# A change to a kernel

A Trainium2 kernel in raw Bass. Each change is traced through the code before it is run; then its result is given, and at the end why.

## The inputs

From the reference program:

~~~python
D_MODEL = 1024
BATCH = 1
SEQ = 256
DEPTH = 1
CHUNK = 64
GLA_HEADS = 4
GLA_DK = 64
GLA_DV = 128
GLA_GATE_RANK = 16
GLA_TAU = 16.0
ATT_HEADS = 8
ATT_DH = 64
IDX_HEADS = 8
IDX_DH = 32
TOPK_MAX = 256
Q_BLOCK = CHUNK
REL_BUCKETS = 32
REL_MAX_DIST = 128
N_GROUPS = 4
EXPERTS_PER_GROUP = 8
N_EXPERTS = N_GROUPS * EXPERTS_PER_GROUP
EXPERT_TOPK = 2
D_EXPERT = 128
EPS = 1e-6
GLA_QK_W = GLA_HEADS * GLA_DK
GLA_V_W = GLA_HEADS * GLA_DV
ATT_W = ATT_HEADS * ATT_DH
IDX_Q_W = IDX_HEADS * IDX_DH
SPLITS = (GLA_QK_W, GLA_QK_W, GLA_V_W, GLA_V_W, GLA_GATE_RANK, ATT_W, ATT_W, ATT_W, IDX_Q_W, IDX_DH, IDX_HEADS, D_MODEL, D_MODEL)
D_IN = 2 * GLA_QK_W + 2 * GLA_V_W + GLA_GATE_RANK + 3 * ATT_W + IDX_Q_W + IDX_DH + IDX_HEADS + 2 * D_MODEL
HEAD_DIM = 64
N_HEADS_FOX = 8
N_HEADS_DIL = 8
D_FOX = N_HEADS_FOX * HEAD_DIM
D_DIL = N_HEADS_DIL * HEAD_DIM
D_MIX = D_FOX + D_DIL
D_PROJ = 3 * D_FOX + 3 * D_DIL + N_HEADS_FOX
BLOCK = 128
ROPE_THETA = 10000.0
NEG = -1e30
def setup_inputs(seed=0):
    out = dict(first_inputs(seed))
    for name, value in second_inputs(seed + 1).items():
        if name != "x":
            out[name + "_2"] = value
    return out
def setup_inputs(seed=0):
    import zlib
    import numpy as np
    out = dict(_drawn_inputs(seed))
    spreads = {}
    factors = {'g_gla': 3.052,
     'g_q': 8.0,
     'g_k': 4.145,
     'b_re': 8.0,
     'q_norm_fox_2': 4.034,
     'q_norm_dil_2': 3.678,
     'k_norm_dil_2': 3.412,
     'out_norm_fox_2': 10.774,
     'out_norm_dil_2': 11.099,
     'b_router_group_2': 15.439,
     'b_router_expert_2': 27.009,
     'norm_ffn_2': 5.396}
    for name, (base, spread) in spreads.items():
        noise = np.random.default_rng([zlib.crc32(name.encode()), seed]).standard_normal(out[name].shape)
        drawn = base * np.exp(spread * noise) if base else spread * noise
        out[name] = jnp.asarray(drawn.astype(out[name].dtype))
    for name, factor in factors.items():
        out[name] = (out[name] * factor).astype(out[name].dtype)
    return out
~~~

## The kernel

This version passes the check below. Parts that the changes do not touch are left out, as marked.

~~~python
from contextlib import ExitStack
import numpy as np
import concourse.bass as bass
from concourse import mybir
F32 = mybir.dt.float32
I32 = mybir.dt.int32
ALU = mybir.AluOpType
ACT = mybir.ActivationFunctionType
AX = mybir.AxisListType
P = 128
T, D = 256, 1024
TT = T // P
# ... lines 13 to 20 left out
NE, NG, EPG = 32, 4, 8
NR_COLS = NG + NE
F1, F2 = 128, 512
EPS = 1e-6
NEG = -1e30
PICKED = -3e38
NEVER = 3e38
SLOTS = 32
NOWHERE = 4 * T
EG = 4
NGRP = NE // EG
RING = 6
SLOT = 4096
QA, KA, VA, RA, AL, QB, KB, VB, QI, KI, WI, GA, GB = (
    0, 256, 512, 1024, 1536, 1552, 2064, 2576, 3088, 3344, 3376, 3384, 4408)
R_MIX, R_FFN, R_MIX2, R_FFN2, R_OFOX, R_ODIL, R_GLA, R_GQ, R_GK, R_FQ, R_FK = (
    0, 8, 16, 24, 32, 36, 40, 41, 42, 43, 44)
NROWS = 45
C_ID, C_AFTER, C_BEFORE, C_ONES, C_UPTO, C_IOTA, C_CHUNK, C_COS, C_SIN, C_TOK, C_FOLD, C_ADM = (
# ... lines 40 to 45 left out
def shape_constants():
    c = np.zeros((P, NCONST1), np.float32)
    i, j = np.arange(P)[:, None], np.arange(P)[None, :]
    c[:, C_ID:C_ID + P] = i == j
    c[:, C_AFTER:C_AFTER + P] = (i > j) & (i // CHUNK == j // CHUNK)
# ... lines 51 to 57 stand in the diff
    inv = (1.0 / np.power(np.float32(10000.0), np.arange(0, DH, 2, dtype=np.float32) / np.float32(DH))).astype(np.float32)
    t, s = np.arange(T)[:, None], np.arange(T)[None, :]
    ang = np.arange(T, dtype=np.float32)[:, None] * inv[None, :]
    def tiles(a):
        return a.reshape(TT, P, -1).transpose(1, 0, 2).reshape(P, -1)
    c[:, C_COS:C_COS + TT * 32] = tiles(np.cos(ang))
    c[:, C_SIN:C_SIN + TT * 32] = tiles(np.sin(ang))
    c[:, C_ADM:C_ADM + TT * T] = tiles(np.where(s < (t // CHUNK + 1) * CHUNK, 0.0, NEG))
    c2 = np.zeros((P, NCONST2), np.float32)
# ... lines 67 to 82 left out
def program(nc, a, out):
    with ExitStack() as ctx:
# ... lines 85 to 90 left out
        x_sb = xx[:, 0:TT * D].rearrange("p (t d) -> p t d", t=TT)
        xnT = xx[:, TT * D:SLOT].rearrange("p (k t) -> p k t", k=KD)
# ... lines 93 to 96 left out
        b_route = sb("b_route", [P, 2, NR_COLS])
# ... lines 98 to 101 left out
        posm = sb("posm", [P, TT, NE + 2 * EG])
# ... lines 103 to 167 left out
        junk = kb3(12, TT, D)
        lg = kb(20, TT * NR_COLS).rearrange("p (t n) -> p t n", t=TT)
        sel = kb(21, TT * NE).rearrange("p (t n) -> p t n", t=TT)
        route_g = kb(22, TT * 2 * 16).rearrange("p (t i n) -> p t i n", t=TT, i=2)
        route_e = kb(23, TT * 2 * 40).rearrange("p (t i n) -> p t i n", t=TT, i=2)
        route_m = kb(24, TT * 2 * 8).rearrange("p (t i n) -> p t i n", t=TT, i=2)
        route_t = kb(25, TT * NG).rearrange("p (t n) -> p t n", t=TT)
        rows = kb(72, P)
        ps = ctx.enter_context(nc.psum_tensor("ps", [P, 8 * 512], F32))
        def bank(b, n=512, o=0):
            return ps[:, b * 512 + o:b * 512 + o + n]
# ... lines 179 to 195 left out
        s_dve = sem("dve_step")
# ... lines 197 to 205 left out
        s_sq = sem("norm_sums")
        s_ms = sem("means")
        s_rt = sem("roots")
        s_xs = sem("norm_scaled")
        s_rs = sem("norm_factors")
        s_ntp = sem("norm_transposed")
# ... lines 212 to 255 left out
        s_fo = sem("forget_product_out")
# ... lines 257 to 265 left out
        s_xn = sem("residual_added")
# ... lines 267 to 274 left out
        s_rl = sem("router_logits")
        s_rexp_in = sem("router_exp_in")
        s_rexp = sem("router_exp")
        s_sel = sem("routed")
        s_cnt = sem("expert_counts")
        s_pos = sem("route_positions")
# ... lines 281 to 306 left out
        ident = const[:, C_ID:C_ID + P]
        ones = const[:, C_ONES:C_ONES + P]
# ... lines 309 to 343 left out
        def _(sp):
            sp.dma_start(const[:, C_ID:C_ID + P], a["shape_const"][:, C_ID:C_ID + P]).then_inc(s_id, 16)
            for tt in range(TT):
                sp.dma_start(x_sb[:, tt, :], a["x"][0][tt * P:(tt + 1) * P, :]).then_inc((s_x, s_x1)[tt], 16)
# ... lines 348 to 436 left out
            sp.wait_ge(s_pos, 2)
# ... lines 438 to 448 left out
                sp.reg_load(rounds[1], nround[0:1, 1:2])
                sp.reg_mov(first[1], 0)
            for n in range(2):
# ... lines 452 to 459 stand in the diff
        x_rstd = stat[:, 174:176]
        m8 = stat[:, 112:120]
        m16 = stat[:, 112:128].rearrange("p (t n) -> p t n", t=TT)
# ... lines 463 to 496 left out
        for b, (wg, we, bg, be) in enumerate((("w_rg", "w_re", "b_rg", "b_re"),
# ... lines 498 to 508 left out
            SMALL.append((b_route[:, b, 0:NG], a[bg][0].partition_broadcast(P)))
            SMALL.append((b_route[:, b, NG:], eb.partition_broadcast(P)))
        SMALL.append((w_fa[:, :, 0:AH], a["w_in_2"][0][:, 6 * 512:].rearrange("(p k) n -> p k n", p=P)))
        SMALL.append((b_fa[:, :], a["b_forget_2"][0].partition_broadcast(P)))
        SMALL.append((g_dil[:, 0, :], a["q_norm_dil_2"][0].partition_broadcast(P)))
        SMALL.append((g_dil[:, 1, :], a["k_norm_dil_2"][0].partition_broadcast(P)))
        N_SMALL = 16 * len(SMALL)
        NTP0 = (0, 4, 12, 16)
# ... lines 517 to 522 stand in the diff
            elif m % 2 == 1:
                eng.wait_ge(s_xn, 2 * (m - 1) + 2 * tt + 2)
            else:
                eng.wait_ge(s_fin_a, tt + 1)
                eng.wait_ge(s_fin_d, tt + 1)
        @block.gpsimd
        def _(pool):
# ... lines 530 to 539 left out
            for tt in range(TT):
                nk = P * (tt + 1)
                pool.wait_ge(s_mask, tt + 1)
                pool.tensor_tensor(bm[tt], bm[tt], pick_mask[:, tt:tt + 1, 0:nk].broadcast_to([P, AH, nk]),
                                   ALU.add).then_inc(s_bm, 1)
# ... lines 545 to 598 left out
        def _(act):
            act.dma_start(gcol[:, 0:KD], a["g_mix"][0].rearrange("(p k) -> p k", p=P)).then_inc(s_gain, 16)
            def root(n):
                act.wait_ge(s_ms, n)
                act.activation(st_r, st_a, ACT.Sqrt).then_inc(s_rt, 1)
            def warm_root(i):
                act.activation(warm[:, 1 + i:2 + i], warm[:, 0:1], ACT.Sqrt)
            def out_sums(i, tt, normalised):
                act.wait_ge(s_on, normalised)
                act.activation(junk_o[i][:, tt, :], o_tm[i][:, tt, :], ACT.Square,
                               accum_out=st_a[:, 2 * i + tt:2 * i + tt + 1]).then_inc(s_osq, 1)
# ... lines 610 to 614 left out
            def both_attentions():
                for i in range(8 + 1):
                    if i < 8:
                        tt, m = PAIRS[i]
                        nk = NKV[tt]
                        for e in range(2):
# ... lines 621 to 623 left out
                            act.activation(p, p, ACT.Exp, scale=-1.0, bias=negmax[:, c:c + 1],
                                           accum_out=rsum[:, c:c + 1]).then_inc(s_fex, 1)
                    if i >= 1:
# ... lines 627 to 631 left out
                        act.activation(two(f_probT[w % 2], nw), two(bank(0), nw), ACT.Copy).then_inc(s_fpT, 1)
                    if i < 8:
                        for e in range(2):
# ... lines 635 to 637 left out
                            act.activation(p, p, ACT.Exp, scale=-1.0, bias=d_negmax[:, c:c + 1],
                                           accum_out=d_rsum[:, c:c + 1]).then_inc(s_dex, 1)
# ... lines 640 to 642 left out
            def norm(m, row):
# ... lines 644 to 648 left out
                def squares():
                    for tt in range(TT):
                        x_ready(act, m, tt)
                        act.activation((junk if m == 0 else junk2)[:, tt, :], x_sb[:, tt, :], ACT.Square,
                                       accum_out=st_a[:, tt:tt + 1]).then_inc(s_sq, 1)
                if m == 0:
                    squares()
                    root(ROOTS["x0"])
                act.wait_ge(s_gain, 16)
                for k in (4, 5, 6, 7) if m == 0 else (0, 1, 4, 5):
                    act.wait_ge(s_ntp, NTP0[m] + k // 2 + 1)
                    act.activation((x_T if m == 0 else xnT)[:, k, :], bank(norm_bank(m) + k // 2, T, (k % 2) * T), ACT.Copy,
                                   scale=gcol[:, row + k:row + k + 1]).then_inc(s_nev_a, 1)
                if m > 0:
                    squares()
                    root(ROOTS[f"x{m}"])
# ... lines 665 to 679 stand in the diff
                if m == 1:
                    for tt in range(TT):
                        act.wait_ge(s_xs, 3 + tt)
                        act.dma_start(xs_dram[tt * P:(tt + 1) * P, :], xs[:, tt, :]).then_inc(s_xd, 16)
            def sparse_attention():
                for i in range(8 + 1):
                    if i < 8:
                        tt, m = PAIRS[i]
                        nk = NKV[tt]
                        for e in range(2):
# ... lines 690 to 692 left out
                            act.activation(p, p, ACT.Exp, scale=-1.0, bias=negmax[:, c:c + 1],
                                           accum_out=rsum[:, c:c + 1]).then_inc(s_ex, 1)
                    if i >= 1:
# ... lines 696 to 699 left out
                        act.activation(two(probT, nw), two(bank(2 * (i % 2)), nw), ACT.Copy).then_inc(s_pT, 1)
            def moe(b):
# ... lines 702 to 706 left out
                def group(n, half):
# ... lines 708 to 710 left out
                    act.activation(pick_T[half], bank(5, T), ACT.Copy).then_inc(s_pkT[0], 1)
                    act.wait_ge(s_ht[0], n1)
                    act.activation(hid[:, 0, :], bank(4, P), ACT.Copy).then_inc(s_hid[0], 1)
                    act.wait_ge(s_y[0], n1)
                    act.activation(y_sb[:, 0:512], bank(4), ACT.Copy).then_inc(s_ysb_a[0], 1)
                def group2(n):
                    for j in range(EG):
                        u1 = act.snap(n * EG + (j + 1))
                        gate(u1, j)
                        if j == 0:
                            act.wait_ge(s_ptp[1], act.snap(n + 1))
                            act.wait_ge(s_scat, act.snap(n * EG + 2))
                            act.activation(pick_T2[:, 0:2 * T], bank(4), ACT.Copy).then_inc(s_pkT[1], 1)
# ... lines 724 to 732 left out
                if b == 0:
                    for tt in range(TT):
                        act.wait_ge(s_last, 2 * tt + 1)
                        act.activation(x_sb[:, tt, 0:512], bank(2 * tt), ACT.Copy).then_inc(s_fin_a, 1)
                else:
                    for n in range(2):
                        act.wait_ge(s_last, 5 + 2 * n)
                        act.activation(x_quarter(2 * n), bank_quarter(2 * n), ACT.Copy).then_inc(s_fin_a, 1)
# ... lines 741 to 745 left out
            act.activation(q_tm[:, 0, :], bank(2), ACT.Copy, scale=x_rstd[:, 0:1]).then_inc(s_pev_a, 1)
# ... lines 747 to 751 left out
            act.activation(idx_tm[:, 0, 384:400], bank(6, GRANK, 296), ACT.Copy).then_inc(s_itm, 1)
            act.wait_ge(s_itp, 1)
            act.activation(qiT, tiles4(6, 2), ACT.Copy).then_inc(s_pev_a, 1)
            for n, dst in ((CH_KB, k_tm), (CH_VB, v_tm)):
                act.wait_ge(s_proj, n + 1)
                act.activation(dst[:, 0, :], bank(2 * (n % 2)), ACT.Copy).then_inc(s_pev_a, 1)
# ... lines 758 to 766 left out
            act.activation(qaT, tiles4(0, 2), ACT.Copy, scale=GDK ** -0.5).then_inc(s_pev_a, 1)
# ... lines 768 to 774 left out
            act.dma_start(scratch.rearrange("h (c i) n -> (h c) i n", i=AH),
                          rel_row[:, :].unsqueeze(1).broadcast_to([P, AH, 512])).then_inc(s_rel_dram, 16)
            act.wait_ge(s_proj, CH_VA + 1)
            act.activation(va[:, 0, :], bank(2), ACT.Copy).then_inc(s_pev_a, 1)
# ... lines 779 to 784 left out
            for n in range(3):
# ... lines 786 to 788 left out
                if n == 0:
                    act.wait_ge(s_go, 1)
                    for i in range(2):
                        act.activation(og.rearrange("p t (n i e) -> p t n i e", n=2, i=2)[:, :, :, i],
                                       bank(6 + i).rearrange("p (t n e) -> p t n e", t=TT, n=2),
                                       ACT.Copy).then_inc(s_gog, 1)
                    root(ROOTS["gla"])
                if n == 1:
                    act.wait_ge(s_gtp, 1)
                    act.activation(gla_T, tiles4(4), ACT.Copy, scale=gcol[:, R_GLA:R_GLA + 1]).then_inc(s_gT, 1)
            act.wait_ge(s_mask, 2)
            act.wait_ge(s_htp, 1)
            act.activation(qT, tiles4(4), ACT.Copy, scale=gcol[:, R_GQ:R_GQ + 1]).then_inc(s_hT_a, 1)
            sparse_attention()
            act.wait_ge(s_otp, 1)
            act.activation(att_T, tiles4(4), ACT.Copy).then_inc(s_oT, 1)
# ... lines 805 to 807 left out
            act.wait_ge(s_rexp_in, 1)
            act.activation(lg, lg, ACT.Exp).then_inc(s_rexp, 1)
            moe(0)
# ... lines 811 to 817 stand in the diff
                if n == 0:
                    act.wait_ge(s_fz, 2)
                    act.activation(f_l, f_z, ACT.Abs).then_inc(s_fe, 1)
# ... lines 821 to 824 left out
                if n == 1:
                    act.wait_ge(s_fc, 1)
                    act.wait_ge(s_clr, 64)
                    for p0, e in ((96, 0), (32, 1)):
                        act.activation(aug_l2[p0:p0 + AH, e],
                                       bank(4, T)[p0:p0 + AH].unsqueeze(1).broadcast_to([AH, AH // 2, T]),
                                       ACT.Copy).then_inc(s_aug, 1)
# ... lines 832 to 841 left out
            act.activation(q2T, tiles4(4), ACT.Copy).then_inc(s_hT_a, 1)
            act.wait_ge(s_proj, CH_BG + 6)
            act.activation(v2_tm[:, 0, :], bank(2), ACT.Copy, scale=x_rstd[:, 0:1]).then_inc(s_pev_a, 1)
# ... lines 845 to 856 left out
            act.activation(lg, lg, ACT.Exp).then_inc(s_rexp, 1)
            moe(1)
        @block.vector
        def _(dve):
            done = [0]
            def step(ins):
                done[0] += 1
                ins.then_inc(s_dve, 1)
                dve.wait_ge(s_dve, done[0])
            def note(ins):
                done[0] += 1
                ins.then_inc(s_dve, 1)
            def rstd(name, n, width):
                dve.tensor_scalar(st_a, st_a, 4.0 / width, 4 * EPS, ALU.mult, ALU.add).then_inc(s_ms, 1)
                dve.wait_ge(s_rt, ROOTS[name])
                dve.wait_ge(s_ms, ROOTS[name])
                step(dve.reciprocal(st_y, st_r))
                step(dve.tensor_tensor(st_z, st_a, st_y, ALU.mult))
                step(dve.scalar_tensor_tensor(out=st_z, in0=st_z, scalar=-1.0, in1=st_y, op0=ALU.mult, op1=ALU.mult))
                step(dve.scalar_tensor_tensor(out=st_y, in0=st_z, scalar=3.0, in1=st_y, op0=ALU.add, op1=ALU.mult))
            def norm(m, row):
                if m == 0:
                    dve.wait_ge(s_gain, 16)
                    for k in range(4):
                        dve.wait_ge(s_ntp, k // 2 + 1)
                        dve.tensor_scalar(x_T[:, k, :], bank(norm_bank(0) + k // 2, T, (k % 2) * T),
                                          gcol[:, row + k:row + k + 1], None, ALU.mult).then_inc(s_nev_d, 1)
                    dve.wait_ge(s_sq, 2)
# ... lines 885 to 889 left out
                    dve.tensor_copy(x_rstd, st_y[:, 0:TT]).then_inc(s_diag, 1)
# ... lines 891 to 893 left out
                    for k in (0, 4):
                        dve.tensor_tensor(xnT[:, k:k + 4, :], x_T[:, k:k + 4, :],
                                          bank(5, T).unsqueeze(1).broadcast_to([P, 4, T]), ALU.mult).then_inc(s_xs, 1)
# ... lines 897 to 900 left out
                for k in (2, 3, 6, 7):
                    dve.wait_ge(s_ntp, NTP0[m] + k // 2 + 1)
                    dve.tensor_scalar(xnT[:, k, :], bank(norm_bank(m) + k // 2, T, (k % 2) * T), gcol[:, row + k:row + k + 1], None,
                                      ALU.mult).then_inc(s_nev_d, 1)
                if m > 0:
# ... lines 906 to 924 stand in the diff
                rstd(name, g, n)
                xv = x.rearrange("p (g n) -> p g n", n=n)
                return dve.tensor_tensor(xv, xv, st_y[:, 0:g].unsqueeze(2).broadcast_to([P, g, n]), ALU.mult)
            def sparse_attention(beside):
                for i in range(8):
# ... lines 930 to 934 left out
                    for e in range(2):
                        c = 8 * tt + 2 * m + e
                        dve.tensor_tensor_reduce(out=prob[i % 2][:, e * T:e * T + nk], in0=bank(4 + e, nk),
                                                 in1=bm[tt][:, 2 * m + e, :], scale=-1.0, scalar=NEVER, op0=ALU.add,
                                                 op1=ALU.min, accum_out=negmax[:, c:c + 1]).then_inc(s_lg, 1)
# ... lines 940 to 968 left out
            def both_attentions():
                for i in range(8):
# ... lines 971 to 975 left out
                    for e in range(2):
                        c = 8 * tt + 2 * m + e
                        dve.tensor_tensor_reduce(out=f_prob[i % 2][:, e * T:e * T + nk], in0=bank(4, nk, e * T),
                                                 in1=const2[:, C2_CAUSAL + tt * T:C2_CAUSAL + tt * T + nk], scale=-1.0,
                                                 scalar=NEVER, op0=ALU.add, op1=ALU.min,
                                                 accum_out=negmax[:, c:c + 1]).then_inc(s_flg, 1)
# ... lines 982 to 986 left out
                    for e in range(2):
                        c = 8 * tt + 2 * m + e
                        dve.tensor_tensor_reduce(out=d_prob[i % 2][:, e * T:e * T + nk], in0=bank(5 + e, nk),
                                                 in1=const2[:, C2_DILMASK + tt * T:C2_DILMASK + tt * T + nk],
                                                 scale=-1.0, scalar=NEVER, op0=ALU.add, op1=ALU.min,
                                                 accum_out=d_negmax[:, c:c + 1]).then_inc(s_dlg, 1)
                    if i == 4:
                        dve.wait_ge(s_proj, CH_BG + 7)
                        dve.tensor_scalar(v2_tm[:, 1, :], bank(3), x_rstd[:, 1:2], None, ALU.mult).then_inc(s_pev_d, 1)
# ... lines 996 to 1000 left out
            def pick_slots(b, c0, i=0):
                shape = [P, TT, EG, SLOTS]
                iota = const[:, C_IOTA:C_IOTA + SLOTS].unsqueeze(1).unsqueeze(1).broadcast_to(shape)
                dve.tensor_tensor(picks[i].rearrange("p t (j s) -> p t j s", j=EG),
                                  posm[:, :, group_columns(c0)].unsqueeze(3).broadcast_to(shape), iota,
                                  ALU.is_equal).then_inc(s_pick[b], 1)
            def weigh_slots(b, c0, picked, i=0):
# ... lines 1008 to 1019 left out
                dve.tensor_tensor(pick_w.rearrange("p t (j s) -> p t j s", j=EG),
                                  picks[i].rearrange("p t (j s) -> p t j s", j=EG),
                                  comb[:, :, group_columns(c0)].unsqueeze(3).broadcast_to(shape),
                                  ALU.mult).then_inc(s_pw, 1)
            def clear_route(b):
                if b == 0:
                    dve.sem_inc(s_pkT[b], 1)
                    dve.sem_inc(s_ysb_a[b], 1)
                    dve.sem_inc(s_ysb_d[b], 1)
                note(dve.memset(route_g[:, :, :, :], NEG))
# ... lines 1030 to 1074 stand in the diff
                step(dve.tensor_reduce(st_a[:, TT:2 * TT], comb[:, :, 0:NE], AX.X, ALU.add))
                step(dve.tensor_tensor(st_a[:, 0:TT], st_a[:, 0:TT], st_a[:, TT:2 * TT], ALU.mult))
                step(dve.reciprocal(st_a[:, 0:TT], st_a[:, 0:TT]))
                step(dve.tensor_tensor(comb[:, :, 0:NE], comb[:, :, 0:NE],
                                       st_a[:, 0:TT].unsqueeze(2).broadcast_to([P, TT, NE]), ALU.mult))
                step(dve.tensor_copy(comb[:, :, NE:], comb[:, :, 0:EG]))
# ... lines 1081 to 1086 stand in the diff
                dve.tensor_copy(nround[0:1, b:b + 1], st_a[0:1, 5:6]).then_inc(s_rounds, 1)
                if b == 0:
                    pick_slots(0, EG, 1)
            def moe(b):
                row = (R_FFN, R_FFN2)[b]
# ... lines 1092 to 1108 left out
                def group(n, r, c_next, half):
# ... lines 1110 to 1114 left out
                    dve.tensor_scalar(token[:, half:half + 1], bank(7, 1, T), float(NOWHERE), None,
                                      ALU.add).then_inc(s_tok, 1)
# ... lines 1117 to 1139 left out
                with dve.Fori(0, rounds) as r:
# ... lines 1141 to 1151 left out
                    dve.tensor_scalar(posm[:, :, :], posm[:, :, :], -float(SLOTS), None,
                                      ALU.add).then_inc(s_posm[b], 1)
                    dve.wait_ge(s_rounds, b + 1)
                    dve.reg_load(rounds, nround[0:1, b:b + 1])
                if b == 0:
                    for tt in range(TT):
                        dve.wait_ge(s_last, 2 * tt + 2)
                        dve.tensor_copy(x_sb[:, tt, 512:1024], bank(2 * tt + 1)).then_inc(s_fin_d, 1)
# ... lines 1160 to 1173 left out
            dve.tensor_scalar(q_tm[:, 1, :], bank(3), x_rstd[:, 1:2], None, ALU.mult).then_inc(s_pev_d, 1)
# ... lines 1175 to 1211 left out
            dve.tensor_copy(rel_rep[:, :].rearrange("p (h c) -> p h c", h=AH),
                            rel_b[:, :].unsqueeze(2).broadcast_to([32, AH, P // AH])).then_inc(s_rep, 1)
# ... lines 1214 to 1236 left out
            group_norm("dsa", arena[:, 0:2048], xs[:, :, :].rearrange("p a b -> p (a b)"), 32, DH).then_inc(s_hn, 1)
# ... lines 1238 to 1277 left out
            for n in range(4):
# ... lines 1279 to 1284 left out
                dve.tensor_tensor(mixT[:, 2 * n:2 * n + 2, :], mixT[:, 2 * n:2 * n + 2, :], gb,
                                  ALU.add).then_inc(s_mix, 1)
            clear_route(0)
            for n, (half, tt) in enumerate(OUT_ORDER):
                xv = x_sb[:, tt, half * 512:half * 512 + 512]
                dve.wait_ge(s_wo, n + 1)
# ... lines 1291 to 1298 stand in the diff
            dve.wait_ge(s_f, 2)
            for tt in range(TT):
                dve.scalar_tensor_tensor(out=f_z[:, tt * AH:(tt + 1) * AH], in0=bank(5, AH, tt * AH),
                                         scalar=x_rstd[:, tt:tt + 1], in1=b_fa[:, :], op0=ALU.mult,
                                         op1=ALU.add).then_inc(s_fz, 1)
            for n, dst in enumerate((q2_tm, k2_tm, q_tm, k_tm, v_tm)):
# ... lines 1305 to 1311 left out
                if n == 1:
# ... lines 1313 to 1320 left out
                    group_norm("dil", arena[:, 20 * 256:28 * 256], kb(12, 2048), 32, DH).then_inc(s_dn, 1)
                if n == 3:
# ... lines 1323 to 1325 left out
                    group_norm("fox", arena[:, 0:2048], kb(12, 2048), 32, DH).then_inc(s_hn, 1)
# ... lines 1327 to 1336 left out
            def add_product(n, i, tt, half, done):
                xv = x_sb[:, tt, half * 512:half * 512 + 512]
                dve.wait_ge(s_wo, 4 + n)
                dve.scalar_tensor_tensor(out=xv, in0=bank(BRANCH_BANK[(i, tt)][half]),
                                         scalar=st_y[:, 2 * i + tt:2 * i + tt + 1], in1=xv, op0=ALU.mult,
                                         op1=ALU.add).then_inc(done, 1)
# ... lines 1343 to 1345 left out
            add_product(1, FOX, 0, 0, s_fo)
            add_product(2, FOX, 0, 1, s_fo)
            forget_outputs(1)
            dilated_outputs(1)
            dve.wait_ge(s_fo, 2)
            add_product(3, DIL, 0, 0, s_xn)
            add_product(4, DIL, 0, 1, s_xn)
            dve.wait_ge(s_osq, 4)
            rstd("out1", 4, AW)
# ... lines 1355 to 1367 stand in the diff
        def _(pe):
            read = [0]
            def mm(dst, w, x, start, stop):
                ins = pe.matmul(dst, w, x, start=start, stop=stop, skip_group_check=True)
                if read[0]:
                    ins.then_inc(s_used, read[0])
                    read[0] = 0
                    return None
                return ins
# ... lines 1377 to 1385 left out
            def transposes(m_count, src, b0, sem_done, every):
                for m in range(m_count):
                    for tt in range(TT):
                        ins = pe.transpose(bank(b0 + m // 2, P, (m % 2) * T + tt * P), src(m, tt), ident)
                        if read[0]:
                            ins.then_inc(s_used, read[0])
# ... lines 1392 to 1394 left out
            def norm(m):
                if m == 0:
                    pe.wait_ge(s_id, 16)
                    for tt in range(TT):
                        x_ready(pe, 0, tt)
                        for k in range(KD):
                            ins = pe.transpose(bank(norm_bank(0) + k // 2, P, (k % 2) * T + tt * P),
                                               x_sb[:, tt, :].rearrange("p (i k) -> p k i", k=KD)[:, k, :], ident)
                            if tt == 1 and k % 2 == 1:
                                ins.then_inc(s_ntp, 1)
                    return
                for tt in range(TT):
                    x_ready(pe, m, tt)
                    for k in range(KD):
                        ins = pe.transpose(bank(norm_bank(m) + k // 2, P, (k % 2) * T + tt * P),
                                           x_sb[:, tt, :].rearrange("p (i k) -> p k i", k=KD)[:, k, :], ident)
                        if tt == 1 and k % 2 == 1:
                            ins.then_inc(s_ntp, 1)
# ... lines 1413 to 1419 stand in the diff
                        read[0] = 0
                    if k % 2 == 1:
                        ins.then_inc(s_ntp, 1)
            def normed_tile(m, tt, k):
                pe.wait_ge((s_nev_a, s_nev_d)[k // 2 % 2], NEV0[m] + 4 * tt + 2 * (k // 4) + k % 2 + 1)
            def router(b, tt):
                for k in range(KD):
                    normed_tile(2 * b + 1, tt, k)
                    if k == 0:
# ... lines 1429 to 1436 stand in the diff
                for tt in range(TT):
                    if tt == 1 and between:
                        between()
                    for k in range(KD):
                        ins = mm(bank(b0 + tt), xnT[:, k, tt * P:(tt + 1) * P], w[:, k, :], k == 0, k == KD - 1)
                ins.then_inc(s_proj, 1)
                read[0] += 1
# ... lines 1444 to 1558 left out
            def out_product(w0, q, src):
                for n, (half, tt) in enumerate(OUT_ORDER):
                    if n < 2:
                        arrived(w0 + half, q)
                    w = slot3(w0 + half, KD, 512)
# ... lines 1564 to 1597 stand in the diff
                done = pe.alloc_register(f"pe_done{b}")
                pe.reg_mov(rounds, 1)
                pe.reg_mov(done, 0)
                def scatter(n1, par, last=False, pieces=range(4)):
# ... lines 1602 to 1629 left out
                def gathered_rows(half, q):
                    pe.wait_ge(s_row[half], val(q * 16))
                    for k in range(KD):
                        ins = pe.transpose(bank(6 + k // 4, P, (k % 4) * P), xg_tm[half][:, k * P:(k + 1) * P], ident)
                        if read[0]:
                            ins.then_inc(s_used, read[0])
# ... lines 1636 to 1658 left out
                def group(n, c, q, half, nth=0):
# ... lines 1660 to 1686 left out
                    pe.transpose(bank(4, P), hid_tm[:, 0], ident).then_inc(s_ht[0], 1)
# ... lines 1688 to 2023 left out
            branch_transposes(FOX, 1)
            pe.wait_ge(s_on, 6)
            branch_transposes(DIL, 1)
# ... lines 2027 to 2041 stand in the diff
         "w_out", "g_ffn", "w_rg", "b_rg", "w_re", "b_re", "w_gate", "w_up", "w_down", "norm_mix_2", "w_in_2",
         "b_forget_2", "q_norm_fox_2", "k_norm_fox_2", "q_norm_dil_2", "k_norm_dil_2", "out_norm_fox_2",
         "out_norm_dil_2", "w_out_2", "norm_ffn_2", "w_router_group_2", "b_router_group_2", "w_router_expert_2",
# ... lines 2045 to 2057 left out
~~~

## The check

Each version is built for the chip and then run in the instruction-level simulator with its race detector on. The run must end, and the outputs must be finite and agree with the reference within bounds. A version can fail by a data race, a semaphore race, a deadlock, NaN or inf, wrong values, a read of memory that it has not written, or a refusal by the build. The simulator fills memory that was never written with NaN and refuses most reads of bytes that still belong to an earlier tile.

## Change 1, to the kernel above

~~~diff
--- before.py
+++ after.py
@@ -51,7 +51,7 @@
     c[:, C_BEFORE:C_BEFORE + P] = i < j
     c[:, C_ONES:C_ONES + P] = 1.0
     c[:, C_UPTO:C_UPTO + P] = i <= j
-    c[:, C_IOTA:C_IOTA + SLOTS] = np.arange(SLOTS)
+    c[:, C_IOTA:C_IOTA + SLOTS] = 1 + np.arange(SLOTS)
     c[:, C_FOLD:C_FOLD + AH] = i % 32 == np.arange(AH)[None, :]
     c[:, C_CHUNK:C_CHUNK + 2] = i // CHUNK == np.arange(2)[None, :]
     c[:, C_TOK:C_TOK + TT] = i + P * np.arange(TT)[None, :] - NOWHERE
@@ -452,8 +452,9 @@
                 sp.wait_ge(s_fin_d, 3 + n)
                 sp.dma_start(out_quarter(2 * n + 1), x_quarter(2 * n + 1)).then_inc(s_out, 16)
             sp.wait_ge(s_out, 64)
-        ROOTS = {"x0": 1, "dsa": 2, "gla": 3, "x1": 4, "x2": 5, "dil": 6, "fox": 7, "out0": 8, "out1": 9,
-                 "x3": 10}
+        ROOTS = {"x0": 1, "dsa": 2, "gla": 3, ("x1", 0): 4, ("x1", 1): 5, "x2": 6, "dil": 7, "fox": 8, "out0": 9,
+                 "out1": 10, ("x3", 0): 11, ("x3", 1): 12}
+        FACTORS = {("x1", 0): 1, ("x1", 1): 2, "x2": 3, ("x3", 0): 4, ("x3", 1): 5}
         st_a, st_r, st_y, st_z = stat[:, 0:32], stat[:, 32:64], stat[:, 64:96], stat[:, 224:256]
         w_idx = stat[:, 96:112]
         warm = stat[:, 168:174]
@@ -517,6 +518,12 @@
         NEV0 = (0, 4, 12, 16)
         def norm_bank(m):
             return 4
+        def tile_place(m, tt, k):
+            if (m, tt) == (3, 0):
+                return bank((0, 2)[k // 2 % 2], P, (2 * (k // 4) + k % 2) * P)
+            return bank(norm_bank(m) + k // 2, P, (k % 2) * T + tt * P)
+        def tile_stat(v, tt):
+            return v[:, 16 + tt:17 + tt]
         def x_ready(eng, m, tt):
             if m == 0:
                 eng.wait_ge((s_x, s_x1)[tt], 16)
@@ -665,15 +672,16 @@
             def norm_by_tile(m, row):
                 for tt in range(TT):
                     x_ready(act, m, tt)
-                    act.activation(junk[:, tt, :], x_sb[:, tt, :], ACT.Square, accum_out=st_a[:, tt:tt + 1]).then_inc(s_sq, 1)
+                    act.activation(junk[:, tt, :], x_sb[:, tt, :], ACT.Square,
+                                   accum_out=tile_stat(st_a, tt)).then_inc(s_sq, 1)
                     for k in (0, 1, 4, 5):
                         act.wait_ge(s_ntp, NTP0[m] + 4 * tt + k // 2 + 1)
-                        act.activation(xnT[:, k, tt * P:(tt + 1) * P],
-                                       bank(norm_bank(m) + k // 2, P, (k % 2) * T + tt * P), ACT.Copy,
+                        act.activation(xnT[:, k, tt * P:(tt + 1) * P], tile_place(m, tt, k), ACT.Copy,
                                        scale=gcol[:, row + k:row + k + 1]).then_inc(s_nev_a, 1)
-                root(ROOTS[f"x{m}"])
-                act.wait_ge(s_rs, m)
+                    act.wait_ge(s_ms, ROOTS[f"x{m}", tt])
+                    act.activation(tile_stat(st_r, tt), tile_stat(st_a, tt), ACT.Sqrt).then_inc(s_rt, 1)
                 for tt in range(TT):
+                    act.wait_ge(s_rs, FACTORS[f"x{m}", tt])
                     act.activation(xs[:, tt, :].rearrange("p (k i) -> p i k", k=KD),
                                    x_sb[:, tt, :].rearrange("p (i k) -> p i k", k=KD), ACT.Copy,
                                    scale=x_rstd[:, tt:tt + 1]).then_inc(s_xs, 1)
@@ -811,7 +819,7 @@
             norm(2, R_MIX2)
             act.wait_ge(s_f, 1)
             act.activation(f_parts, bank(2, T), ACT.Copy).then_inc(s_fpe, 1)
-            act.wait_ge(s_rs, 2)
+            act.wait_ge(s_rs, FACTORS["x2"])
             for n, dst in enumerate((q2_tm, k2_tm, q_tm, k_tm, v_tm)):
                 act.wait_ge(s_proj, CH_BG + n + 1)
                 act.activation(dst[:, 0, :], bank(2 * (n % 2)), ACT.Copy, scale=x_rstd[:, 0:1]).then_inc(s_pev_a, 1)
@@ -906,19 +914,25 @@
                     dve.wait_ge(s_sq, 2 * m + 2)
                     rstd(f"x{m}", TT, D)
                     dve.tensor_copy(x_rstd, st_y[:, 0:TT]).then_inc(s_rs, 1)
-                    dve.wait_ge(s_rs, m)
+                    dve.wait_ge(s_rs, FACTORS[f"x{m}"])
             def norm_tile(m, row, tt):
                 dve.wait_ge(s_xn, 2 * (m - 1) + 2 * tt + 2)
                 for k in (2, 3, 6, 7):
                     dve.wait_ge(s_ntp, NTP0[m] + 4 * tt + k // 2 + 1)
-                    dve.tensor_scalar(xnT[:, k, tt * P:(tt + 1) * P],
-                                      bank(norm_bank(m) + k // 2, P, (k % 2) * T + tt * P),
+                    dve.tensor_scalar(xnT[:, k, tt * P:(tt + 1) * P], tile_place(m, tt, k),
                                       gcol[:, row + k:row + k + 1], None, ALU.mult).then_inc(s_nev_d, 1)
-            def norm_factors(m):
-                dve.wait_ge(s_sq, 2 * m + 2)
-                rstd(f"x{m}", TT, D)
-                dve.tensor_copy(x_rstd, st_y[:, 0:TT]).then_inc(s_rs, 1)
-                dve.wait_ge(s_rs, m)
+            def norm_factors(m, tt):
+                a, r, y, z = [tile_stat(v, tt) for v in (st_a, st_r, st_y, st_z)]
+                dve.wait_ge(s_sq, 2 * m + tt + 1)
+                dve.tensor_scalar(a, a, 4.0 / D, 4 * EPS, ALU.mult, ALU.add).then_inc(s_ms, 1)
+                dve.wait_ge(s_rt, ROOTS[f"x{m}", tt])
+                dve.wait_ge(s_ms, ROOTS[f"x{m}", tt])
+                step(dve.reciprocal(y, r))
+                step(dve.tensor_tensor(z, a, y, ALU.mult))
+                step(dve.scalar_tensor_tensor(out=z, in0=z, scalar=-1.0, in1=y, op0=ALU.mult, op1=ALU.mult))
+                dve.scalar_tensor_tensor(out=x_rstd[:, tt:tt + 1], in0=z, scalar=3.0, in1=y, op0=ALU.add,
+                                         op1=ALU.mult).then_inc(s_rs, 1)
+                dve.wait_ge(s_rs, FACTORS[f"x{m}", tt])
             def group_norm(name, x, sq, g, n):
                 step(dve.tensor_tensor(sq, x, x, ALU.mult))
                 step(dve.tensor_reduce(st_a[:, 0:g], sq.rearrange("p (g n) -> p g n", n=n), AX.X, ALU.add))
@@ -1030,45 +1044,41 @@
                 note(dve.memset(route_e[:, :, :, :], NEVER))
                 step(dve.memset(route_m[:, :, :, :], NEVER))
                 step(dve.memset(route_g[:, :, 0, 8:15], NEVER))
+            def route_tile(b, tt):
+                gl, gr, el, er = [v[:, tt, i, :] for v in (route_g, route_e) for i in range(2)]
+                mg, me = route_m[:, tt, 0, :], route_m[:, tt, 1, :]
+                m_tile, g_off = m16[:, tt, :], route_t[:, tt, 0:NG]
+                dve.wait_ge(s_rl, 2 * b + tt + 1)
+                step(dve.scalar_tensor_tensor(out=lg[:, tt, :], in0=bank(4, NR_COLS, tt * NR_COLS),
+                                              scalar=x_rstd[:, tt:tt + 1], in1=b_route[:, b, :], op0=ALU.mult,
+                                              op1=ALU.add))
+                step(dve.tensor_copy(gl[:, 0:NG], lg[:, tt, 0:NG]))
+                step(dve.max(m_tile, gl[:, 0:8]))
+                step(dve.tensor_copy(mg[:, 0:1], m_tile[:, 0:1]))
+                step(dve.match_replace(gr, mg, gl, PICKED))
+                step(dve.tensor_scalar(g_off, gr[:, 0:NG], PICKED, NEG, ALU.not_equal, ALU.mult))
+                step(dve.tensor_tensor(el[:, 0:NE].rearrange("p (g e) -> p g e", g=NG),
+                                       lg[:, tt, NG:].rearrange("p (g e) -> p g e", g=NG),
+                                       g_off.unsqueeze(2).broadcast_to([P, NG, EPG]), ALU.add))
+                step(dve.max(m_tile, el[:, 0:NE]))
+                step(dve.tensor_copy(me[:, 0:2], m_tile[:, 0:2]))
+                step(dve.match_replace(er, me, el, PICKED))
+                dve.tensor_scalar(sel[:, tt, :], er[:, 0:NE], PICKED, None, ALU.is_equal).then_inc(s_sel, 1)
             def route(b):
-                gl, gr, el, er = route_g[:, :, 0, :], route_g[:, :, 1, :], route_e[:, :, 0, :], route_e[:, :, 1, :]
+                el = route_e[:, :, 0, :]
                 mg, me = route_m[:, :, 0, :], route_m[:, :, 1, :]
-                dve.wait_ge(s_rl, b + 1)
-                for tt in range(TT):
-                    step(dve.scalar_tensor_tensor(out=lg[:, tt, :], in0=bank(4, NR_COLS, tt * NR_COLS),
-                                                  scalar=x_rstd[:, tt:tt + 1], in1=b_route[:, b, :], op0=ALU.mult,
-                                                  op1=ALU.add))
-                step(dve.tensor_copy(gl[:, :, 0:NG], lg[:, :, 0:NG]))
-                note(dve.max(m16[:, 0, :], gl[:, 0, 0:8]))
-                step(dve.max(m16[:, 1, :], gl[:, 1, 0:8]))
-                step(dve.tensor_copy(mg[:, :, 0:1], m16[:, :, 0:1]))
-                note(dve.match_replace(gr[:, 0, :], mg[:, 0, :], gl[:, 0, :], PICKED))
-                step(dve.match_replace(gr[:, 1, :], mg[:, 1, :], gl[:, 1, :], PICKED))
-                g_off = route_t[:, :, 0:NG]
-                step(dve.tensor_scalar(g_off, gr[:, :, 0:NG], PICKED, -NEG, ALU.is_equal, ALU.mult))
-                step(dve.tensor_scalar(g_off, g_off, NEG, None, ALU.add))
-                step(dve.tensor_tensor(el[:, :, 0:NE].rearrange("p t (g e) -> p t g e", g=NG),
-                                       lg[:, :, NG:].rearrange("p t (g e) -> p t g e", g=NG),
-                                       g_off.unsqueeze(3).broadcast_to([P, TT, NG, EPG]), ALU.add))
-                note(dve.max(m16[:, 0, :], el[:, 0, 0:NE]))
-                step(dve.max(m16[:, 1, :], el[:, 1, 0:NE]))
-                step(dve.tensor_copy(me[:, :, 0:2], m16[:, :, 0:2]))
-                note(dve.match_replace(er[:, 0, :], me[:, 0, :], el[:, 0, :], PICKED))
-                step(dve.match_replace(er[:, 1, :], me[:, 1, :], el[:, 1, :], PICKED))
-                dve.tensor_scalar(sel, er[:, :, 0:NE], PICKED, None, ALU.is_equal).then_inc(s_sel, 1)
                 step(dve.tensor_tensor(lg[:, :, 0:NG], lg[:, :, 0:NG], mg[:, :, 0:1].broadcast_to([P, TT, NG]),
                                        ALU.subtract))
                 dve.tensor_tensor(lg[:, :, NG:], el[:, :, 0:NE], me[:, :, 0:1].broadcast_to([P, TT, NE]),
                                   ALU.subtract).then_inc(s_rexp_in, 1)
-                dve.wait_ge(s_sel, b + 1)
+                dve.wait_ge(s_sel, 2 * b + 2)
                 dve.wait_ge(s_pos, b + 1)
                 step(dve.scalar_tensor_tensor(out=posm[:, :, 0:NE],
                                               in0=bank(5, TT * NE).rearrange("p (t n) -> p t n", t=TT), scalar=1.0,
                                               in1=sel, op0=ALU.add, op1=ALU.mult))
-                step(dve.tensor_scalar(posm[:, :, 0:NE], posm[:, :, 0:NE], -1.0, None, ALU.add))
+                pick_slots(b, 0)
                 step(dve.tensor_scalar(posm[:, :, NE:], posm[:, :, 0:2 * EG], -float(SLOTS), None, ALU.add))
                 dve.sem_inc(s_posm[b], 1)
-                pick_slots(b, 0)
                 dve.wait_ge(s_rexp, b + 1)
                 step(dve.tensor_reduce(st_a[:, 0:TT], lg[:, :, 0:NG], AX.X, ALU.add))
                 step(dve.tensor_tensor(comb[:, :, 0:NE], lg[:, :, NG:], sel, ALU.mult))
@@ -1081,6 +1091,7 @@
                 dve.wait_ge(s_cnt, b + 1)
                 weigh_slots(b, 0, 1)
                 step(dve.tensor_reduce(st_a[0:1, 4:5], bank(4, NE)[0:1], AX.X, ALU.max))
+                step(dve.tensor_scalar(st_a[0:1, 4:5], st_a[0:1, 4:5], float(SLOTS), None, ALU.add))
                 step(dve.tensor_scalar(st_a[0:1, 8:16], const[0:1, C_IOTA:C_IOTA + T // SLOTS], float(SLOTS),
                                        st_a[0:1, 4:5], ALU.mult, ALU.is_lt))
                 step(dve.tensor_reduce(st_a[0:1, 5:6], st_a[0:1, 8:16], AX.X, ALU.add))
@@ -1291,8 +1302,11 @@
                 dve.tensor_tensor(xv, bank(2 * tt + half), xv, ALU.add).then_inc(s_xn, 1)
                 if n == 2:
                     norm_tile(1, R_FFN, 0)
+                    norm_factors(1, 0)
+                    route_tile(0, 0)
             norm_tile(1, R_FFN, 1)
-            norm_factors(1)
+            norm_factors(1, 1)
+            route_tile(0, 1)
             route(0)
             moe(0)
             norm(2, R_MIX2)
@@ -1355,13 +1369,16 @@
             dve.sem_inc(s_orf, 1)
             clear_route(1)
             add_product(5, FOX, 1, 0, s_fo)
+            norm_tile(3, R_FFN2, 0)
+            norm_factors(3, 0)
             add_product(6, FOX, 1, 1, s_fo)
             dve.wait_ge(s_fo, 4)
             add_product(7, DIL, 1, 0, s_xn)
-            norm_tile(3, R_FFN2, 0)
+            route_tile(1, 0)
             add_product(8, DIL, 1, 1, s_xn)
             norm_tile(3, R_FFN2, 1)
-            norm_factors(3)
+            norm_factors(3, 1)
+            route_tile(1, 1)
             route(1)
             moe(1)
         @block.tensor
@@ -1413,7 +1430,7 @@
             def norm_tile(m, tt):
                 x_ready(pe, m, tt)
                 for k in range(KD):
-                    ins = pe.transpose(bank(norm_bank(m) + k // 2, P, (k % 2) * T + tt * P),
+                    ins = pe.transpose(tile_place(m, tt, k),
                                        x_sb[:, tt, :].rearrange("p (i k) -> p k i", k=KD)[:, k, :], ident)
                     if read[0]:
                         ins.then_inc(s_used, read[0])
@@ -1429,8 +1446,13 @@
                         normed_tile(2 * b + 1, tt, 1)
                     ins = mm(bank(4, NR_COLS, tt * NR_COLS), xnT[:, k, tt * P:(tt + 1) * P], w_route[b][:, k, :],
                              k == 0, k == KD - 1)
-                if tt == 1:
-                    ins.then_inc(s_rl, 1)
+                ins.then_inc(s_rl, 1)
+            def open_accumulator(b, half, tt):
+                pe.wait_ge(s_xn, 4 * b + 2 * tt + half + 1)
+                mm(bank(2 * tt + half), ident, x_sb[:, tt, half * 512:half * 512 + 512], True, False)
+            def open_quarters(tt, parts):
+                for part in parts:
+                    mm(bank(part, T, tt * T), ident, x_sb[:, tt, part * T:(part + 1) * T], True, False)
             def normed(m, k):
                 pe.wait_ge((s_nev_a, s_nev_d)[k // 2 % 2], NEV0[m] + 2 * (k // 4) + k % 2 + 1)
             def tm_chunk(w, b0, between=None):
@@ -1564,34 +1586,34 @@
                     for k in range(KD):
                         if n == 0 and k % 2 == 0:
                             pe.wait_ge(s_mix, 4 + k // 2 + 1)
+                        if (n, k) == (3, 2):
+                            router(0, 0)
                         ins = mm(bank(2 * tt + half), src[:, k, tt * P:(tt + 1) * P], w[:, k, :], k == 0,
                                  k == KD - 1)
                     ins.then_inc(s_wo, 1)
                     read[0] += n >= 2
                     if n == 2:
                         norm_tile(1, 0)
-                router(0, 0)
+                open_accumulator(0, 0, 0)
                 norm_tile(1, 1)
             def moe(b, q_base):
-                def open_accumulator(half, tt):
-                    pe.wait_ge(s_xn, 4 * b + 2 * tt + half + 1)
-                    mm(bank(2 * tt + half), ident, x_sb[:, tt, half * 512:half * 512 + 512], True, False)
                 router(b, 1)
                 if b == 0:
-                    open_accumulator(0, 0)
-                    open_accumulator(1, 0)
-                    open_accumulator(0, 1)
-                    open_accumulator(1, 1)
+                    open_accumulator(0, 1, 0)
+                    open_accumulator(0, 0, 1)
+                    open_accumulator(0, 1, 1)
                 else:
-                    for part in range(4):
-                        mm(bank(part), ident, x_sb[:, :, part * T:(part + 1) * T], True, False)
-                pe.wait_ge(s_sel, b + 1)
+                    open_quarters(0, (1, 3))
+                    open_quarters(1, range(4))
                 before = const[:, C_BEFORE:C_BEFORE + P]
                 pe.wait_ge(s_nev_a, NEV0[2 * b + 1] + 8)
                 pe.wait_ge(s_nev_d, NEV0[2 * b + 1] + 8)
-                mm(bank(5, 2 * NE), before, sel[:, :, :], True, False)
-                mm(bank(5, NE, NE), ones, sel[:, 0, :], False, True).then_inc(s_pos, 1)
+                pe.wait_ge(s_sel, 2 * b + 1)
+                mm(bank(5, NE, NE), ones, sel[:, 0, :], True, False)
+                mm(bank(5, NE), before, sel[:, 0, :], True, True)
                 mm(bank(4, NE), ones, sel[:, 0, :], True, False)
+                pe.wait_ge(s_sel, 2 * b + 2)
+                mm(bank(5, NE, NE), before, sel[:, 1, :], False, True).then_inc(s_pos, 1)
                 mm(bank(4, NE), ones, sel[:, 1, :], False, True).then_inc(s_cnt, 1)
                 pe.wait_ge(s_xs, 2 * b + 4)
                 rounds = pe.alloc_register(f"pe_rounds{b}")
@@ -2027,15 +2049,15 @@
             branch_product(DIL, 0, 1, w_dil)
             pe.wait_ge(s_fo, 2)
             branch_product(FOX, 1, 0, w_fox)
+            norm_tile(3, 0)
             branch_product(FOX, 1, 1, w_fox)
             read[0] += 1
             branch_product(DIL, 1, 0, w_dil)
-            pe.wait_ge(s_fo, 4)
-            norm_tile(3, 0)
+            router(1, 0)
             branch_product(DIL, 1, 1, w_dil)
-            router(1, 0)
+            read[0] += 1
+            open_quarters(0, (0, 2))
             norm_tile(3, 1)
-            read[0] += 1
             moe(1, q1)
 CONSTS = ("shape_const", "shape_const2", "shape_onehot", "shape_heads")
 NAMES = ("x", "g_mix", "w_in", "w_alpha2", "b_alpha", "g_gla", "w_br_gla", "g_q", "g_k", "rel_bias", "w_br_att",
~~~

### Trace

1. Hunks in order.
- `C_IOTA` holds 1..32 instead of 0..31.
- `ROOTS` and `FACTORS` are renumbered per tile (`s_rt`, `s_ms`, `s_rs`).
- `tile_place` puts tile 0 of m=3 in banks 0 and 2. `tile_stat` uses column 16+tt of `st_a`, `st_r`, `st_y`, `st_z`.
- ACT `norm_by_tile` takes each tile's root in turn and waits `s_rs` per tile.
- The x2 waits go by `FACTORS["x2"]`.
- DVE `norm_factors(m, tt)` writes one column of `x_rstd`.
- `route_tile` splits the routing by tile: `s_rl` and `s_sel` go up by two per block. `route` keeps the rest and drops the -1 on `posm`.
- `weigh`/round count: SLOTS is added to the maximum.
- DVE order changes for both blocks.
- PE: `tile_place` in `norm_tile`, `s_rl` for each tile, `open_accumulator` moved out of `moe`, new `open_quarters`, router(0,0) inside the fourth output product, the `before` product into bank 5 split by tile, and a new order for block 1.

2. Does the iota shift keep the slots? `posm` is (pos+1)*sel, so an unselected token has 0 and matches none of 1..32. The first selected has 1. The second copy subtracts 32, giving 33..64 -> 1..32. The round test was 32*i < count and is now 32*(i+1) < count+32, the same for i=0..7. The new `step(dve.tensor_scalar(st_a[0:1, 4:5], ...))` is waited for before its reader. Equal; other readers of `C_IOTA` are in omitted lines, if any.

3. Counts. `s_ms`/`s_rt`: x0 1, dsa 2, gla 3, x1 4 and 5, x2 6, dil 7, fox 8, out 9 and 10, x3 11 and 12, in the order DVE issues them. `s_rs`: 1, 2, 3, 4, 5. `s_sq` for m=1 is 2*1+tt+1 = 3, 4, and for m=3 it is 7, 8; ACT makes two per norm. `s_rl` is 1, 2 and 3, 4; `s_sel` likewise. All agree.

4. Can block 0 deadlock? PE issues n=2, then `norm_tile(1, 0)`, two steps of n=3, then router(0,0), which waits for ACT and DVE evacuations of tile 0. DVE at n==2 has raised `s_xn` to 3, evacuates, then waits `s_sq` 3 (ACT), `s_rt` 4 (ACT) and `s_rl` 1 (PE). ACT evacuates before it waits `s_ms` 4. Nothing that PE needs to finish n=3 waits for `s_xn` 4, which DVE then adds. No cycle closes.

5. Is `mm` returning None a build error? `if read[0]:` attaches `s_used` and returns None. After n=2 `read[0]` is 1 and the first transpose of `norm_tile(1, 0)` takes it, so router(0,0) sees 0 and its last `ins` is an instruction. After n=3 `open_accumulator(0, 0, 0)` takes it and uses no result. In block 1, `read[0] += 1` is followed by `open_quarters`, which also ignores the result. Closed by those lines.

6. Are the statistics columns safe? `add_product` reads `st_y[:, 2 * i + tt]`, columns 0 to 3. `norm_factors(3, 0)` between products 5 and 6 writes columns 16 of y and z. Disjoint. `rstd("out1", 4, AW)` covers all 32 columns, and ACT's square of tile 0 needs only `s_xn` 6, which precedes it. `dve.sem_inc(s_orf, 1)` follows that `rstd`; ACT's side of it is in omitted lines. Left open, without weight.

7. Routing arithmetic. `(gr != PICKED) * NEG` gives 0 for the picked group and NEG elsewhere, what the two old steps gave. Each dependent DVE pair goes through `step` or a wait on another semaphore (`sel` by `s_sel`), as the Trainium skill's VectorE page requires for a same-engine read after write. `dve.max` reads 8 columns of `gl`, preset by `clear_route`. Closes.

8. Bank 5, with the written-bits. First: `mm(bank(5, NE, NE), ones, sel[:, 0, :], True, False)` writes columns 32:64 and sets their bits. Second: `mm(bank(5, NE), before, sel[:, 0, :], True, True)` writes columns 0:32 with start again. Third: `mm(bank(5, NE, NE), before, sel[:, 1, :], False, True)` is meant to add to columns 32:64. Does the second start touch those columns? The Trainium skill's PSUM page states that a `first_mm` matmul clears the bits of the whole 2 KiB bank over the quadrants written, not just its own columns. All are 128-partition outputs, so columns 32:64 become clear and the third matmul overwrites. The count of tile 0's tokens per expert is lost.

9. What follows from step 8: if expert e has 10 tokens in tile 0, its first token in tile 1 should get position 10 and gets 0. `posm` becomes 1 instead of 11 and collides with tile 0's first token; the slot's one-hot then selects two tokens, and their gathered index and row are wrong. The old code had one start over `bank(5, 2 * NE)` and then added. Values stay finite as far as the printed lines tell, but wrong, on every schedule.

10. The same question for `open_quarters`. In block 1, `open_quarters(0, (0, 2))` and `(1, 3)` start columns 0:256 of banks 0..3. `open_quarters(1, range(4))` starts columns 256:512 of the same banks and clears the bits of 0:256. The later accumulations into tile 0's half, meant to add to the residual, would overwrite it where they come without start. The old single matmul covered both tiles. `open_accumulator` in block 0 is free of this: each covers 512 columns, a whole bank. A second loss of the same kind.

11. Bank 4 counts. `mm(bank(4, NE), ones, sel[:, 0, :], True, False)` now follows only `s_sel` 2b+1, while `route_tile(b, 1)` on DVE reads `bank(4, NR_COLS, 36)` after `s_rl` 2b+2. No semaphore orders the two. Columns 0:32 against 36:72 are disjoint bytes but one bank and the same quadrants, which the PSUM page calls a collision if simultaneous. Its own group is sound: one start, then an add in the same columns, and nothing else starts in bank 4 between.

12. `tile_place(3, 0)`: k=0,1,4,5 are in bank 0, and `s_ntp` rises after k=1. ACT may read k=0 from bank 0 while PE writes k=4 there. Again disjoint bytes and one bank, unordered. The old layout gave each increment a whole bank. These two are possible B findings, depending on overlap and on the detector's grain.

13. `BRANCH_BANK` stands in omitted lines, so overlaps of banks 0, 2 and 4 with tile 1's branch products cannot be decided. PE order in block 1 otherwise has no cycle: DVE's `route_tile(1, 0)` needs `s_rl` 3, issued before the last branch product.

14. Weighing: the restart in bank 5 is met first, in block 0, and loses data on every schedule; the restart in banks 0..3 repeats it in block 1. The bank overlaps of steps 11 and 12 are schedule-dependent between disjoint columns and come second. Forecast: the run should end with finite outputs that disagree with the reference.

Verdict before the run: it gives wrong values (chance of passing: 27 in 100).

### Result

The version failed with a data race.

~~~text
PsumBankConflict: PSUM bank conflict (core 0): DVE READ(ps) and the earlier PE WRITE(ps) both use PSUM bank 4, partitions 0-31, and nothing orders them: the earlier instruction is PE instruction #573 and engine DVE is only synchronized with PE instructions through #567.
Prior Instruction I-2705 :  PE Matmult out=[dt.float32@ps_set+2048:[[4096, 128], [1, 32]]] in=[dt.float32@arena_set+5376:[[23040, 128], [1, 32]], dt.float32@const_set+384:[[812, 128], [1, 128]]] start_tensor_calc=True stop_tensor_calc=False tile_size=(128, 128) tile_position=(0, 0) 
Current Instruction I-1349 : DVE TensorScalarPtr wait:S[router_logits]>=2 out=[dt.float32@arena_set+5156:[[23040, 128], [1, 36]]] in=[dt.float32@ps_set+2084:[[4096, 128], [1, 36]], dt.float32@stat_set+175:[[256, 128], [1, 1]], dt.float32@b_route_set:[[72, 128], [1, 36]]] op0=AluOpType.mult reverse0=False op1=AluOpType.add reverse1=False apply_transpose=False is_tensor_scalar_addr=False is_scalar_tensor_tensor=True is_tensor_tensor_scan=False negate_second_output=False  update:S[dve_step]++1
~~~

## Trying a fix

Step 11's overlap: PE #573 is the count `ones` matmul, 32 columns of bank 4; DVE's read is `route_tile(0, 1)` after `router_logits` 2, ordered only through #567. It must follow `s_sel` 2b+2. Steps 12 (same slip), 8 and 10 are mended too.

~~~diff
--- before.py
+++ after.py
@@ -523,4 +523,6 @@
                 return bank((0, 2)[k // 2 % 2], P, (2 * (k // 4) + k % 2) * P)
             return bank(norm_bank(m) + k // 2, P, (k % 2) * T + tt * P)
+        def tile_written(m, tt, k):
+            return NTP0[m] + 4 * tt + (k | 4 if (m, tt) == (3, 0) else k) // 2 + 1
         def tile_stat(v, tt):
             return v[:, 16 + tt:17 + tt]
@@ -676,5 +678,5 @@
                                    accum_out=tile_stat(st_a, tt)).then_inc(s_sq, 1)
                     for k in (0, 1, 4, 5):
-                        act.wait_ge(s_ntp, NTP0[m] + 4 * tt + k // 2 + 1)
+                        act.wait_ge(s_ntp, tile_written(m, tt, k))
                         act.activation(xnT[:, k, tt * P:(tt + 1) * P], tile_place(m, tt, k), ACT.Copy,
                                        scale=gcol[:, row + k:row + k + 1]).then_inc(s_nev_a, 1)
@@ -919,5 +921,5 @@
                 dve.wait_ge(s_xn, 2 * (m - 1) + 2 * tt + 2)
                 for k in (2, 3, 6, 7):
-                    dve.wait_ge(s_ntp, NTP0[m] + 4 * tt + k // 2 + 1)
+                    dve.wait_ge(s_ntp, tile_written(m, tt, k))
                     dve.tensor_scalar(xnT[:, k, tt * P:(tt + 1) * P], tile_place(m, tt, k),
                                       gcol[:, row + k:row + k + 1], None, ALU.mult).then_inc(s_nev_d, 1)
@@ -1453,5 +1455,5 @@
             def open_quarters(tt, parts):
                 for part in parts:
-                    mm(bank(part, T, tt * T), ident, x_sb[:, tt, part * T:(part + 1) * T], True, False)
+                    mm(bank(part, T, tt * T), ident, x_sb[:, tt, part * T:(part + 1) * T], tt == 0, False)
             def normed(m, k):
                 pe.wait_ge((s_nev_a, s_nev_d)[k // 2 % 2], NEV0[m] + 2 * (k // 4) + k % 2 + 1)
@@ -1610,8 +1612,8 @@
                 pe.wait_ge(s_nev_d, NEV0[2 * b + 1] + 8)
                 pe.wait_ge(s_sel, 2 * b + 1)
+                mm(bank(5, NE), before, sel[:, 0, :], True, True)
                 mm(bank(5, NE, NE), ones, sel[:, 0, :], True, False)
-                mm(bank(5, NE), before, sel[:, 0, :], True, True)
+                pe.wait_ge(s_sel, 2 * b + 2)
                 mm(bank(4, NE), ones, sel[:, 0, :], True, False)
-                pe.wait_ge(s_sel, 2 * b + 2)
                 mm(bank(5, NE, NE), before, sel[:, 1, :], False, True).then_inc(s_pos, 1)
                 mm(bank(4, NE), ones, sel[:, 1, :], False, True).then_inc(s_cnt, 1)
~~~

`s_sel` 2b+2 comes after the bank 4 read. For tile 0 of m=3, ACT and DVE now wait for the last transpose into banks 0 and 2 (`s_ntp` 19 and 20); PE does not wait for them meanwhile, so no cycle arises. The bank 5 swap leaves the second group's bits set. `tt == 0` lets tile 1 overwrite clear bits and keeps tile 0's. The hidden `BRANCH_BANK` against banks 0, 2 and 4 remains the chief risk. Chance of passing: 72 in 100.

The patched version passed the check.

The run confirms that the patched version passes; it was not run on a chip. The count product now follows the routing read, which cures the reported fault. The wait costs the overlap of that product with tile 1's routing, and `tile_written` costs evacuating a bank while later transposes fill it. No run tested the bank 5, `open_quarters` or `tile_written` hunks alone. One matmul per bank in `moe` would also mend step 10.

## Why change 1 failed

Two engines' accesses to one PSUM bank and quadrant need an order even when their columns are disjoint. The message applies that rule, and the Trainium skill's PSUM page measures overlapping accesses on a chip as `PSUM_COLLISION` with wrong reads. Before the change, `pe.wait_ge(s_sel, b + 1)` stood ahead of all these products, and `s_sel` rose only after both tiles' logits were read.

The trace in hindsight. Step 14 went wrong. Step 11 had named the exact pair and "No semaphore orders the two", yet step 14 called the overlaps "schedule-dependent between disjoint columns" and put them second. Step 12's last sentence had already let both findings depend on overlap. The check runs with its race detector on, and the missing order is present on every schedule. The conflict stops the run in block 0, while wrong values show only when outputs are compared at the end.

The failing run did not reach the losses of steps 8 and 10. The bank 5 restart comes just before #573 in PE order, but the product that should add waits for `s_sel` 2, which DVE raises only after the refused read. By the PSUM page's zero region the loss of step 8 stands, and that of step 10 stands if the later accumulations, in omitted lines, come without start; neither was run alone. In step 12 the printed lines leave the evacuations of k = 0 to 3 unordered with the later transposes into the same bank, 0 or 2; those of k = 4 to 7 already waited for the transposes they read, the last ones there. The patched version mends all three, and its pass does not show which of them the check would have refused.

To carry over. When a PSUM product is moved ahead of a wait, list every other engine's pending read or write of that bank in the same 32-partition quadrants, in any columns, and find the semaphore that orders them. Rank a missing order above wrong values, since the detector stops the run before outputs are compared.
